# A change to a kernel

A Trainium2 kernel in Tile. Each change is traced through the code before it is run; then its result is given, and at the end why.

## The inputs

From the reference program:

~~~python
D_MODEL = 1024
BATCH = 1
SEQ = 256
DEPTH = 1
GRID_W = 64
CTX_LEN = 256
RET_HEADS = 8
RET_QK_DIM = 64
RET_V_DIM = 128
RET_QK_WIDTH = RET_HEADS * RET_QK_DIM
RET_V_WIDTH = RET_HEADS * RET_V_DIM
CHUNK = 128
ROPE_BASE = 10000.0
FOURIER_GROUPS = 4
FOURIER_GROUP_DIM = 128
FOURIER_WIDTH = FOURIER_GROUPS * FOURIER_GROUP_DIM
Q_OFF = 0
K_OFF = Q_OFF + RET_QK_WIDTH
V_OFF = K_OFF + RET_QK_WIDTH
G_OFF = V_OFF + RET_V_WIDTH
F_OFF = G_OFF + RET_V_WIDTH
IN_COLS = F_OFF + FOURIER_WIDTH
N_BRANCHES = 2
FFN_DIM = 2816
CONV_W = 3
N_MOD = 6
EPS = 1e-6
CHUNK_2 = 64
RMS_EPS = 1e-6
RW_HEADS = 8
RW_HEAD_DIM = 64
RW_WIDTH = RW_HEADS * RW_HEAD_DIM
RW_DECAY_LORA = 64
RW_AAA_LORA = 64
RW_GATE_LORA = 128
RW_GN_EPS = 64e-5
ML_HEADS = 4
ML_HEAD_DIM = 128
ML_WIDTH = ML_HEADS * ML_HEAD_DIM
ML_CONV = 4
ML_NORM_EPS = 1e-5
N_BRANCH = 2
PEER_HEADS = 8
PEER_KEYS = 128
PEER_EXPERTS = PEER_KEYS * PEER_KEYS
PEER_QDIM = 256
PEER_HALF = PEER_QDIM // 2
PEER_TOPK = 16
def setup_inputs(seed=0):
    out = dict(first_inputs(seed))
    for name, value in second_inputs(seed + 1).items():
        if name != "x":
            out[name + "_2"] = value
    return out
def setup_inputs(seed=0):
    import zlib
    import numpy as np
    out = dict(_drawn_inputs(seed))
    spreads = {}
    factors = {'b_mod': 2.731,
     'b_branch_gate': 36.556,
     'conv_b': 6.423,
     'norm1_g_2': 2.767,
     'rw_a0_2': 3.164,
     'rw_k_k_2': 64.0,
     'rw_k_a_2': 4.749,
     'rw_gn_w_2': 41.584,
     'rw_gn_b_2': 41.92,
     'ml_conv_q_b_2': 59.304,
     'ml_conv_k_b_2': 63.312,
     'ml_b_i_2': 64.0,
     'ml_norm_w_2': 39.84,
     'gate_b_2': 7.488,
     'norm2_g_2': 25.536,
     'final_g_2': 7.718}
    for name, (base, spread) in spreads.items():
        noise = np.random.default_rng([zlib.crc32(name.encode()), seed]).standard_normal(out[name].shape)
        drawn = base * np.exp(spread * noise) if base else spread * noise
        out[name] = __import__('jax').numpy.asarray(drawn.astype(out[name].dtype))
    for name, factor in factors.items():
        out[name] = (out[name] * factor).astype(out[name].dtype)
    return out
~~~

## The kernel

This version passes the check below. Parts that the changes do not touch are left out, as marked.

~~~python
import math
from contextlib import ExitStack
import numpy as np
import concourse.bass as bass
import concourse.tile as tile
from concourse import mybir
from concourse._compat import with_exitstack
F32 = mybir.dt.float32
F32R = mybir.dt.float32r
BF16 = mybir.dt.bfloat16
U32 = mybir.dt.uint32
AF = mybir.ActivationFunctionType
ALU = mybir.AluOpType
AX = mybir.AxisListType
PSUM = bass.MemoryType.PSUM
P = 128
T = 256
D = 1024
KT = D // P
NB = T // P
RH = 8
FFN = 2816
NUP = 11
TOPK = 16
PH = 8
NUPS = (11, 11, 11, 11)
EPS = 1e-6
def _blob(parts):
    cols, off, arrs = {}, 0, []
    for name, a in parts:
        a = np.asarray(a, np.float32)
        full = np.zeros((P, int(np.prod(a.shape[1:]))), np.float32)
        full[: a.shape[0]] = a.reshape(a.shape[0], -1)
        cols[name] = (off, a.shape)
        off += full.shape[1]
        arrs.append(full)
    return np.ascontiguousarray(np.concatenate(arrs, axis=1)), cols
def _consts1():
# ... lines 39 to 57 left out
    _DFT = np.ascontiguousarray(np.concatenate([dl[:P], dl[P:], dd], axis=1).astype(np.float32))
    c = np.arange(384)[None, :] - 128 - p[:, None]
    lk = p[:, None] + 128 * np.arange(2)[None, :]
    return [
        ("rot", rot), ("cos", cos), ("sin", sin),
        ("toepa", np.maximum(c, 0)), ("toepb", np.maximum(-c, 0)),
        ("ip1", np.tile(t + 1, (P, 1))), ("rev", np.tile(T - t, (P, 1))),
        ("wl", np.stack([255 - lk, lk], axis=1)),
    ]
def _consts2():
    p = np.arange(P)
    t = np.arange(T)
    same = (p[:, None] // 64) == (p[None, :] // 64)
# ... lines 71 to 88 left out
    return [
# ... lines 90 to 94 left out
        ("reset", np.tile((t % 64 != 0), (P, 1))),
        ("causal", p[:, None] <= p[None, :]),
    ]
def _cols(v):
    return np.asarray(v).reshape(-1, P).T
def _vec1(i):
    parts = [
        ("bmod", _cols(i["b_mod"][0])), ("n1w", _cols(i["norm1_w"][0])), ("n2w", _cols(i["norm2_w"][0])),
        ("fnw", _cols(i["final_norm_w"])), ("bbg", _cols(i["b_branch_gate"][0])),
        ("cw", np.stack([_cols(i["conv_w"][0, j]) for j in range(3)], axis=1)),
        ("cb", _cols(i["conv_b"][0])),
        ("dfp", _cols(np.repeat(i["ret_decay_f"][0], 64))), ("dbp", _cols(np.repeat(i["ret_decay_b"][0], 64))),
        ("dfr", np.broadcast_to(i["ret_decay_f"][0], (P, 8))), ("dbr", np.broadcast_to(i["ret_decay_b"][0], (P, 8))),
        ("cv", np.stack([_cols(i["c"][0]), _cols(i["c_ctx"])], axis=2)),
    ]
    return parts
def _vec2(i):
    g = lambda n: i[n + "_2"][0]
    parts = [
        ("n1g", _cols(g("norm1_g"))), ("mu", _cols(g("rw_mu"))), ("w0", _cols(g("rw_w0"))),
        ("a0", _cols(g("rw_a0"))), ("kk", _cols(g("rw_k_k"))), ("ka", _cols(g("rw_k_a"))),
        ("rk", _cols(g("rw_r_k").reshape(-1))), ("gnw", _cols(g("rw_gn_w"))), ("gnb", _cols(g("rw_gn_b"))),
        ("cqw", np.stack([_cols(g("ml_conv_q_w")[j]) for j in range(4)], axis=1)), ("cqb", _cols(g("ml_conv_q_b"))),
        ("ckw", np.stack([_cols(g("ml_conv_k_w")[j]) for j in range(4)], axis=1)), ("ckb", _cols(g("ml_conv_k_b"))),
        ("mnw", _cols(g("ml_norm_w"))), ("gb", _cols(g("gate_b"))), ("n2g", _cols(g("norm2_g"))),
        ("bi", g("ml_b_i").reshape(4, 1)), ("bf", g("ml_b_f").reshape(4, 1)),
    ]
    return parts
def _chunks(w, width=512):
    k, n = w.shape
    return np.ascontiguousarray(w.reshape(k // P, P, n // width, width).transpose(2, 1, 0, 3))
def _layout(i):
# ... lines 127 to 130 left out
    io = np.ascontiguousarray(np.stack([np.eye(P), np.ones((P, P)), np.ones((P, P)), np.tile(np.arange(P), (P, 1))], axis=1).astype(np.float32))
# ... lines 132 to 134 left out
                          for j in range(NUP)], axis=1)
    w2 = i["w_in_2"][0]
    a = {
        "xt": ft(i["x"][0]), "ct": ft(i["ctx"][0]),
        "vec1": v1, "con1": k1, "cv2": v2, "io": io, "dft": _DFT,
        "lora": np.ascontiguousarray(np.concatenate(
            [np.concatenate([i["rw_w_up_2"][0], i["rw_a_up_2"][0]], axis=0), i["rw_g_up_2"][0]], axis=1)),
        "wmod": _chunks(i["w_mod"][0]), "win": _chunks(i["w_in"][0]),
        "wro": _chunks(i["w_ret_out"][0]), "wfo": _chunks(i["w_four_out"][0]),
        "wbg": _chunks(i["w_branch_gate"][0]), "wo": _chunks(i["w_out"][0]),
        "wup": _chunks(wup),
        "wdn": np.ascontiguousarray(i["w_down"][0].reshape(NUP, 2, P, D).transpose(0, 2, 1, 3)),
        "wrw": _chunks(w2[:, :1536]), "wlo": _chunks(w2[:, 1536:1792], 256),
        "wml": _chunks(w2[:, 1792:3840]), "wif": _chunks(w2[:, 3840:3848], 8), "wg2": _chunks(w2[:, 3848:]),
        "prw": _chunks(i["p_rw_2"][0]), "pml": _chunks(i["p_ml_2"][0]), "wo2": _chunks(i["w_out_2"][0]),
        "wq": _chunks(i["peer_w_q_2"][0]),
        "skt": np.ascontiguousarray(i["peer_sub_keys_2"][0].reshape(16, P, P).transpose(2, 0, 1)),
        "put": np.ascontiguousarray(i["peer_u_2"][0].reshape(P, P, KT, P).transpose(0, 3, 2, 1)),
        "pv": np.ascontiguousarray(i["peer_v_2"][0].reshape(P, P, D)),
        "fg": np.ascontiguousarray(i["final_g_2"].reshape(1, D)),
    }
    return a, (v1c, k1c), v2c
class _Slots:
    def __init__(self, pool, classes):
        self.pool = pool
        self.classes = sorted(classes)
        self.free_ = {c: [f"s{c}_{i}" for i in range(n)] for c, n in classes}
        self.at = {}
    def __call__(self, shape, name, dt=F32):
        n = int(np.prod(shape[1:])) * 4
        c = next(c for c, _ in self.classes if c >= n)
        tag = self.free_[c].pop(0)
        t = self.pool.tile(shape, dt, tag=tag, name=name)
        self.at[name] = (c, tag)
        return t
    def free(self, *names):
        for n in names:
            c, tag = self.at.pop(n)
            self.free_[c].append(tag)
class _Builder:
    def __init__(self, tc, a, v1c, v2c, out, dbg):
        self.tc, self.nc, self.a, self.out, self.dbg = tc, tc.nc, a, out, dbg
        self.v1c, self.v2c = v1c, v2c
        self.beside = None
    def dump(self, name, ap):
        if self.dbg is not None and name in self.dbg:
            self.nc.sync.dma_start(self.dbg[name], ap)
    def ps(self, name, dt=F32):
        return self.pp.tile([P, 512], dt, tag="b", name=name, bufs=4)
    def psd(self, name):
        return self.pp.tile([P, 512], F32, tag="d", name=name, bufs=4)
    def tmp(self, shape, name, dt=F32):
        n = int(np.prod(shape[1:]))
        tag, bufs = next(x for x in (("t1", 6), ("t2", 4)) if int(x[0][1:]) * 256 >= n)
        return self.tp.tile(shape, dt, tag=tag, name=name, bufs=bufs)
    def split(self, src, h, l):
        self.nc.scalar.copy(h, src)
        self.nc.vector.tensor_sub(l, src, h.bitcast(F32))
    def weights(self, src, n=512, kts=2):
        nc = self.nc
        w = kts * n
        v = lambda t: t[:, :w].rearrange("p (k n) -> p k n", k=kts)
        wf = v(self.wp.tile([P, 1024], F32, tag="wf", name="wf", bufs=4))
        wh = v(self.wp.tile([P, 1024], F32R, tag="wh", name="wh", bufs=3))
        wl = v(self.wp.tile([P, 1024], F32R, tag="wl", name="wl", bufs=3))
        nc.sync.dma_start(wf, src)
        self.split(wf, wh, wl)
        return wh, wl
    def mm_b(self, ps, w, xs, k0, kts, c0, start, stop):
        nc, (xh, xl), (wh, wl) = self.nc, xs, w
        for k in range(kts):
            s, e = start and k == 0, stop and k == kts - 1
            p, q = wh[:, k, c0:c0 + P], wl[:, k, c0:c0 + P]
            nc.tensor.matmul(ps, p, xh[:, k0 + k, :], start=s, stop=False, skip_group_check=True)
            nc.tensor.matmul(ps, p, xl[:, k0 + k, :], start=False, stop=False, skip_group_check=True)
            nc.tensor.matmul(ps, q, xh[:, k0 + k, :], start=False, stop=e, skip_group_check=True)
    def mm_a(self, ps, w, xs, k0, kts, b, n, start, stop):
        nc, (xh, xl), (wh, wl) = self.nc, xs, w
        for k in range(kts):
            s, e = start and k == 0, stop and k == kts - 1
            x, y = xh[:, k0 + k, b * P:(b + 1) * P], xl[:, k0 + k, b * P:(b + 1) * P]
            nc.tensor.matmul(ps, x, wh[:, k, :n], start=s, stop=False)
            nc.tensor.matmul(ps, x, wl[:, k, :n], start=False, stop=False)
            nc.tensor.matmul(ps, y, wh[:, k, :n], start=False, stop=e)
    def lin(self, src, kts, n, bs=(), as_=()):
        pb = [[self.psd("psb").rearrange("p (a t) -> p a t", a=2) for _ in range(n // 256)] for _ in bs]
        pa = [[self.psd("psa") for _ in range(NB)] for _ in as_]
        st = min(1024 // n, kts)
        for k0 in range(0, kts, st):
            w = self.weights(src[:, k0:k0 + st], n, st)
            if self.beside is not None:
                self.beside()
            s, e = k0 == 0, k0 + st == kts
            for (x, _), pl in zip(bs, pb):
                for i in range(n // P):
                    self.mm_b(pl[i // 2][:, i % 2], w, x, k0, st, i * P, s and i % 2 == 0, e)
            for (x, _), pl in zip(as_, pa):
                for b in range(NB):
                    self.mm_a(pl[b][:, :n], w, x, k0, st, b, n, s, e)
        for (_, f), pl in zip(bs, pb):
            for i, ps in enumerate(pl):
                f(ps, 2 * i)
        for (_, f), pl in zip(as_, pa):
            for b, ps in enumerate(pl):
                f(ps[:, :n], b)
    def rstd(self, xt):
        nc = self.nc
        ps = self.psd("pss")
        for k in range(KT):
            sq = self.tmp([P, T], "sq")
            nc.scalar.activation(sq, xt[:, k], AF.Square)
            nc.tensor.matmul(ps[:, :T], self.ones, sq, start=k == 0, stop=k == KT - 1)
        r = self.tmp([P, T], "rstd")
        nc.scalar.activation(r, ps[:, :T], AF.Sqrt, bias=self.eps, scale=1.0 / D)
        nc.vector.reciprocal(r, r)
        return r
    def normed(self, xt, r, mul, add, name):
        nc, S = self.nc, self.S
        if name == "hx":
            h, l = (self.hp.tile([P, KT, T], F32R, tag=i, name=name + i) for i in "hl")
        else:
            h, l = (S([P, KT, T], name + i, F32R) for i in "hl")
        for k in range(KT):
            t = self.tmp([P, T], "nt")
            nc.vector.tensor_mul(t, xt[:, k], r)
            if add is None:
                nc.vector.tensor_scalar(t, t, mul[:, k:k + 1], None, op0=ALU.mult)
            else:
                nc.vector.tensor_scalar(t, t, mul[:, k:k + 1], add[:, k:k + 1], op0=ALU.mult, op1=ALU.add)
            self.split(t, h[:, k], l[:, k])
        return h, l
    def blob(self, src, cols, name, tag, width):
        t = self.cp.tile([P, width], F32, tag=tag, name=name)
        self.nc.sync.dma_start(t[:, :src.shape[1]], src)
        def get(n):
            o, shp = cols[n]
            w = int(np.prod(shp[1:]))
            ap = t[:shp[0], o:o + w]
            if len(shp) == 3:
                ap = ap.rearrange("p (a b) -> p a b", a=shp[1])
            return ap
        return get
    def block1(self, xt):
        nc, tc, a, S = self.nc, self.tc, self.a, self.S
        V = self.V1
        xct = S([P, KT, T], "xct")
        nc.sync.dma_start(xct, a["ct"])
        ident, ones = self.ident, self.ones
        cp = self.gp
        cs = cp.tile([P, KT, 2], F32, name="cs")
        nc.scalar.activation(cs, V("cv"), AF.Silu)
        mod = cp.tile([P, 48], F32, name="mod")
        modc = cp.tile([P, 16], F32, name="modc")
        def mod_load(j, k0):
            wf = self.wp.tile([P, 1024], F32, tag="wf", name="wf", bufs=4).rearrange("p (k n) -> p k n", k=2)
            nc.sync.dma_start(wf, a["wmod"][j][:, k0:k0 + 2])
            return wf
        def mod_pe(j):
            ps = self.ps("psm")
            for k0 in range(0, KT, 2):
                wf = mod_load(j, k0)
                for k in range(2):
                    nc.tensor.matmul(ps[:2], cs[:, k0 + k, :], wf[:, k, :], start=k0 + k == 0, stop=k0 + k == KT - 1)
            row = self.tmp([2, 512], "mrow")
            nc.scalar.copy(row, ps[:2])
            pt = self.ps("pst").rearrange("p (n c) -> p n c", c=2)
            for n in range(4):
                nc.tensor.transpose(pt[:, n, :], row[:, n * P:(n + 1) * P], ident[:2, :2])
            b = V("bmod")[:, 4 * j:4 * j + 4]
            nc.vector.tensor_add(mod[:, 4 * j:4 * j + 4], pt[:, :4, 0], b)
            nc.vector.tensor_add(modc[:, 4 * j:4 * j + 4], pt[:, :4, 1], b)
        def mod_dve(j):
            acc = self.tmp([P, 512], "macc")
            for k0 in range(0, KT, 2):
                wf = mod_load(j, k0)
                for k in range(2):
                    if k0 + k == 0:
                        nc.vector.tensor_scalar(acc, wf[:, k], cs[:, 0, 0:1], None, op0=ALU.mult)
                    else:
                        nc.vector.scalar_tensor_tensor(acc, wf[:, k], cs[:, k0 + k, 0:1], acc, op0=ALU.mult, op1=ALU.add)
            pt = self.ps("pst")
            for n in range(4):
                nc.tensor.matmul(pt[:, n:n + 1], acc[:, n * P:(n + 1) * P], ones[:, 0:1], start=True, stop=True)
            nc.vector.tensor_add(mod[:, 4 * j:4 * j + 4], pt[:, :4], V("bmod")[:, 4 * j:4 * j + 4])
        for j in range(4):
            mod_pe(j)
        self.C1 = C = self.blob(a["con1"], self.v1c[1], "con1", "blob", self.wid)
        m1 = cp.tile([P, 2, KT], F32, name="m1")
        nc.vector.scalar_tensor_tensor(m1[:, 0], mod[:, 8:16], 1.0, V("n1w"), op0=ALU.add, op1=ALU.mult)
        nc.vector.scalar_tensor_tensor(m1[:, 1], modc[:, 8:16], 1.0, V("n1w"), op0=ALU.add, op1=ALU.mult)
        r = self.rstd(xt)
        rc = self.rstd(xct)
        hx = self.normed(xt, r, m1[:, 0], mod[:, 0:8], "hx")
        hc = self.normed(xct, rc, m1[:, 1], modc[:, 0:8], "hc")
        S.free("xct")
        lgp = cp.tile([P, 2, 4], F32, name="lgp")
        lgr = cp.tile([P, 2, 8], F32, name="lgr")
        for i, (s, d) in enumerate((("dfp", "dfr"), ("dbp", "dbr"))):
            nc.scalar.activation(lgp[:, i], V(s), AF.Exp)
            nc.scalar.activation(lgr[:, i], V(d), AF.Exp)
        nc.vector.tensor_scalar(lgp, lgp, -1.0, None, op0=ALU.mult)
        nc.vector.tensor_scalar(lgr, lgr, -1.0, None, op0=ALU.mult)
        wl = C("wl")
        wctx = cp.tile([P, 2, 2, 8], F32, name="wctx")
        for i in range(2):
            for b in range(2):
                t = self.tmp([P, 8], "wct")
                nc.vector.tensor_scalar(t, lgr[:, i], wl[:, i, b:b + 1], None, op0=ALU.mult)
                nc.scalar.activation(wctx[:, i, b], t, AF.Exp)
        kt = S([P, 4, T], "kt")
        kw = S([P, 2, 2, 512], "kw")
        def rope(dst, scale):
            def consume(ps, n0):
                s = self.tmp([P, 2, T], "rs")
                nc.scalar.activation(s, ps, AF.Copy, scale=scale)
                pr = self.ps("psr").rearrange("p (a t) -> p a t", a=2)
                for i in range(2):
                    nc.tensor.matmul(pr[:, i], C("rot"), s[:, i], start=True, stop=True)
                u = self.tmp([P, 2, T], "ru")
                nc.vector.tensor_mul(u, pr, C("sin")[:, None, :].to_broadcast([P, 2, T]))
                d = dst[:, n0:n0 + 2]
                nc.vector.tensor_mul(d, s, C("cos")[:, None, :].to_broadcast([P, 2, T]))
                nc.vector.tensor_add(d, d, u)
            return consume
        def kctx(ps, b):
            ps = ps.rearrange("p (h d) -> p h d", h=8)
            for i in range(2):
                nc.vector.tensor_mul(kw[:, i, b].rearrange("p (h d) -> p h d", h=8), ps,
                                     wctx[:, i, b, :, None].to_broadcast([P, 8, 64]))
        self.lin(a["win"][1], KT, 512, bs=[(hx, rope(kt, 1.0))], as_=[(hc, kctx)])
        qt = S([P, 4, T], "qt")
        self.lin(a["win"][0], KT, 512, bs=[(hx, rope(qt, 0.125))])
        v = S([P, 2, D], "v")
        vc = S([P, 2, D], "vc")
        for j in range(2):
            def copy_to(dst, j=j):
                def f(ps, b):
                    nc.scalar.copy(dst[:, b, j * 512:(j + 1) * 512], ps)
                return f
            self.lin(a["win"][2 + j], KT, 512, as_=[(hc, copy_to(vc)), (hx, copy_to(v))])
        S.free("hch", "hcl")
        st = S([P, 2, 4, P], "st")
        for i in range(2):
            ps = self.ps("psst").rearrange("p (a e) -> p a e", a=4)
            for h in range(RH):
                for b in range(2):
                    nc.tensor.matmul(ps[64 * (h % 2):64 * (h % 2) + 64, h // 2, :], kw[:, i, b, h * 64:(h + 1) * 64],
                                     vc[:, b, h * P:(h + 1) * P], start=b == 0, stop=b == 1)
            nc.scalar.copy(st[:, i], ps)
        S.free("kw", "vc")
        self.dump("qt", qt)
        self.dump("kt", kt)
        self.dump("st", st)
        stat = cp.tile([P, 2, RH, 2], F32, name="stat")
        o = S([P, 2, D], "o")
        for h in range(RH):
            rows = slice(64 * (h % 2), 64 * (h % 2) + 64)
            if h % 2 == 0:
                qd = self.tmp([P, 2, T], "qd")
                for i, n in enumerate(("ip1", "rev")):
                    nc.scalar.activation(qd[:, i], C(n), AF.Exp, scale=lgp[:, i, h // 2:h // 2 + 1])
                    nc.vector.tensor_mul(qd[:, i], qd[:, i], qt[:, h // 2])
            e = self.tmp([P, 384], "toe")
            nc.vector.tensor_scalar(e, C("toepb"), lgr[:, 1, h:h + 1], None, op0=ALU.mult)
            nc.vector.scalar_tensor_tensor(e, C("toepa"), lgr[:, 0, h:h + 1], e, op0=ALU.mult, op1=ALU.add)
            nc.scalar.activation(e, e, AF.Exp)
            nc.vector.tensor_add(e[:, 128:256], e[:, 128:256], ident)
            ps = self.ps("pssc").rearrange("p (a t) -> p a t", a=2)
            pt = self.tmp([P, 2, T], "pt")
            for j in range(2):
                nc.tensor.matmul(ps[:, j], kt[rows, h // 2, j * P:(j + 1) * P], qt[rows, h // 2, :], start=True, stop=True)
                nc.vector.tensor_mul(pt[:, j], ps[:, j], e[:, 128:384] if j == 0 else e[:, 0:256])
            po = self.ps("pso")
            for b in range(2):
                q = po[:, b * P:(b + 1) * P]
                for j in range(2):
                    nc.tensor.matmul(q, pt[:, j, b * P:(b + 1) * P], v[:, j, h * P:(h + 1) * P], start=j == 0, stop=False)
                for i in range(2):
                    nc.tensor.matmul(q, qd[rows, i, b * P:(b + 1) * P], st[rows, i, h // 2, :], start=False, stop=i == 1)
            for b in range(2):
                bs = self.tmp([P, 6], "bs")
                nc.vector.bn_stats(bs, po[:, b * P:(b + 1) * P])
                nc.vector.bn_aggr(stat[:, b, h], bs)
            nc.scalar.copy(o[:, :, h * P:(h + 1) * P], po[:, :256].rearrange("p (b e) -> p b e", b=2))
        self.dump("o", o)
        gs = S([P, 2, D], "gs")
        for j in range(2):
            def silu(ps, b, j=j):
                nc.scalar.activation(gs[:, b, j * 512:(j + 1) * 512], ps, AF.Silu)
            self.lin(a["win"][4 + j], KT, 512, as_=[(hx, silu)])
            mod_dve(4 + j)
        f = S([P, 2, 512], "f")
        def fcopy(ps, b):
            nc.scalar.copy(f[:, b], ps)
        self.lin(a["win"][6], KT, 512, as_=[(hx, fcopy)])
        mod_dve(10)
        mod_dve(11)
        gr = S([P, KT, T], "gr")
        gf = S([P, KT, T], "gf")
        for j in range(4):
            def gates(ps, n0, j=j):
                for i in range(2):
                    n = 4 * j + n0 + i
                    nc.scalar.activation((gr if n < 8 else gf)[:, n % 8], ps[:, i], AF.Sigmoid, bias=V("bbg")[:, n:n + 1])
            self.lin(a["wbg"][j], KT, 512, bs=[(hx, gates)])
            mod_dve(6 + j)
        foh = S([P, 4, T], "foh", F32R)
        fol = S([P, 4, T], "fol", F32R)
        dl = self.wp.tile([P, 1024], F32, tag="wf", name="dl", bufs=4)
        nc.sync.dma_start(dl, a["dft"][:, :1024])
        dl = dl.rearrange("p (b t) -> p b t", b=2)
        dd = self.tmp([P, 256], "dd")
        nc.sync.dma_start(dd, a["dft"][:, 1024:])
        for g in range(4):
            ps = self.ps("psf")
            for b in range(2):
                nc.tensor.matmul(ps, f[:, b, g * P:(g + 1) * P], dl[:, b, :], start=b == 0, stop=b == 1)
            s = self.tmp([P, 2, T], "fs")
            nc.scalar.copy(s, ps.rearrange("p (a t) -> p a t", a=2))
            pz = self.ps("psz")
            for i in range(2):
                nc.tensor.matmul(pz[:, :T], dd[:, i * P:(i + 1) * P], s[:, i], start=i == 0, stop=i == 1)
            self.split(pz[:, :T], foh[:, g], fol[:, g])
        S.free("f")
        S.free("v", "kt", "qt", "st")
        rs = cp.tile([P, 2, RH], F32, name="rs8")
        nc.scalar.activation(rs, stat[:, :, :, 1], AF.Sqrt, bias=self.eps)
        nc.vector.reciprocal(rs, rs)
        for b in range(2):
            for h in range(RH):
                hs = slice(h * P, (h + 1) * P)
                nc.vector.tensor_scalar(o[:, b, hs], o[:, b, hs], stat[:, b, h, 0:1], rs[:, b, h:h + 1],
                                        op0=ALU.subtract, op1=ALU.mult)
            nc.vector.tensor_mul(o[:, b], o[:, b], gs[:, b])
        roh, rol = (self.hp.tile([P, KT, T], F32R, tag=i, name="ro" + i) for i in "hl")
        for b in range(2):
            for q in range(2):
                pt = self.ps("pstr").rearrange("p (a t) -> p a t", a=4)
                for i in range(4):
                    nc.tensor.transpose(pt[:, i], o[:, b, (4 * q + i) * P:(4 * q + i + 1) * P], ident)
                self.split(pt, roh[:, 4 * q:4 * q + 4, b * P:(b + 1) * P], rol[:, 4 * q:4 * q + 4, b * P:(b + 1) * P])
        S.free("gs", "o")
        mh, ml = self.merge(gr, gf, (a["wro"], KT, (roh, rol)), (a["wfo"], 4, (foh, fol)))
        S.free("foh", "fol", "gr", "gf")
        for j in range(2):
            def yout(ps, n0, j=j):
                for i in range(2):
                    n = 4 * j + n0 + i
                    nc.vector.scalar_tensor_tensor(xt[:, n], ps[:, i], mod[:, 16 + n:17 + n], xt[:, n], op0=ALU.mult, op1=ALU.add)
            self.lin(a["wo"][j], KT, 512, bs=[((mh, ml), yout)])
        S.free("mh", "ml")
        self.dump("x1", xt)
        m2 = cp.tile([P, KT], F32, name="m2")
        nc.vector.scalar_tensor_tensor(m2, mod[:, 32:40], 1.0, V("n2w"), op0=ALU.add, op1=ALU.mult)
        r = self.rstd(xt)
        h2 = self.normed(xt, r, m2, mod[:, 24:32], "hx")
        cw, cb = V("cw"), V("cb")
        acc = [self.ps("acc").rearrange("p (a t) -> p a t", a=2) for _ in range(4)]
        def down(j, fh, fl):
            for k in range(2):
                w = self.weights(a["wdn"][j][:, k:k + 1], D, 1)
                for n in range(8):
                    self.mm_b(acc[n // 2][:, n % 2], w, (fh[:, k:k + 1], fl[:, k:k + 1]), 0, 1, n * P,
                              j == 0 and k == 0 and n % 2 == 0, j == NUP - 1 and k == 1)
        late = None
        for j in range(NUP):
            act = {}
            def conv(ps, n0, j=j):
                cv = self.tmp([P, 2, T], "cv")
                for i in range(2):
                    n = (0 if n0 == 0 else 22) + 2 * j + i
                    nc.scalar.activation(cv[:, i], ps[:, i], AF.Identity, bias=cb[:, n:n + 1], scale=cw[:, 1, n:n + 1])
                    nc.vector.scalar_tensor_tensor(cv[:, i, 1:], ps[:, i, :T - 1], cw[:, 0, n:n + 1], cv[:, i, 1:], op0=ALU.mult, op1=ALU.add)
                    nc.vector.scalar_tensor_tensor(cv[:, i, :T - 1], ps[:, i, 1:], cw[:, 2, n:n + 1], cv[:, i, :T - 1], op0=ALU.mult, op1=ALU.add)
                act[n0] = cv
            self.lin(a["wup"][j], KT, 512, bs=[(h2, conv)])
            nc.scalar.activation(act[0], act[0], AF.Gelu_apprx_tanh)
            nc.vector.tensor_mul(act[0], act[0], act[2])
            fh = S([P, 2, T], "fh%d" % j, F32R)
            fl = S([P, 2, T], "fl%d" % j, F32R)
            self.split(act[0], fh, fl)
            if j:
                down(j - 1, *late)
                S.free("fh%d" % (j - 1), "fl%d" % (j - 1))
            late = (fh, fl)
        down(NUP - 1, *late)
        S.free("fh%d" % (NUP - 1), "fl%d" % (NUP - 1))
        for n in range(8):
            nc.vector.scalar_tensor_tensor(xt[:, n], acc[n // 2][:, n % 2], mod[:, 40 + n:41 + n], xt[:, n], op0=ALU.mult, op1=ALU.add)
        self.dump("mod", mod)
        self.dump("x2", xt)
        r = self.rstd(xt)
        for k in range(KT):
            nc.vector.tensor_mul(xt[:, k], xt[:, k], r)
            nc.vector.tensor_scalar(xt[:, k], xt[:, k], V("fnw")[:, k:k + 1], None, op0=ALU.mult)
        self.dump("x3", xt)
    def merge(self, gr, gf, one, two):
        nc, S = self.nc, self.S
        for j in range(2):
            def first(ps, n0, j=j):
                n = 4 * j + n0
                nc.vector.tensor_mul(gf[:, n:n + 2], ps, gf[:, n:n + 2])
            self.lin(two[0][j], two[1], 512, bs=[(two[2], first)])
        mh = S([P, KT, T], "mh", F32R)
        ml = S([P, KT, T], "ml", F32R)
        for j in range(2):
            def second(ps, n0, j=j):
                n = 4 * j + n0
                nc.vector.tensor_mul(gr[:, n:n + 2], ps, gr[:, n:n + 2])
                nc.vector.tensor_add(gr[:, n:n + 2], gr[:, n:n + 2], gf[:, n:n + 2])
                self.split(gr[:, n:n + 2], mh[:, n:n + 2], ml[:, n:n + 2])
            self.lin(one[0][j], one[1], 512, bs=[(one[2], second)])
        return mh, ml
    def block2(self, xt, C, V):
        nc, tc, a, S = self.nc, self.tc, self.a, self.S
        r = self.rstd(xt)
        hx = self.normed(xt, r, V("n1g"), None, "hx")
        pre = {}
        def early():
            for n in ("mq", "mk", "og"):
                pre[n] = S([P, 4, T], n)
            for n in ("gr", "gf"):
                pre[n] = S([P, KT, T], n)
        self.early, self.pre = early, pre
        rho, gc = self.ml_gates(hx, C, V)
        yr = self.rwkv(hx, C, V)
        ym = self.mlstm(hx, C, V, rho, gc)
        gr, gf = pre["gr"], pre["gf"]
        for j in range(4):
            def gates(ps, n0, j=j):
                for i in range(2):
                    n = 4 * j + n0 + i
                    nc.scalar.activation((gr if n < 8 else gf)[:, n % 8], ps[:, i], AF.Sigmoid, bias=V("gb")[:, n:n + 1])
            self.lin(a["wg2"][j], KT, 512, bs=[(hx, gates)])
        mh, ml = self.merge(gr, gf, (a["prw"], 4, yr), (a["pml"], 4, ym))
        S.free("yrh", "yrl", "ymh", "yml", "gr", "gf")
        for j in range(2):
            def yout(ps, n0, j=j):
                n = 4 * j + n0
                nc.vector.tensor_add(xt[:, n:n + 2], ps, xt[:, n:n + 2])
            self.lin(a["wo2"][j], KT, 512, bs=[((mh, ml), yout)])
        S.free("mh", "ml")
        self.dump("x4", xt)
    def rwkv(self, hx, C, V):
        nc, tc, a, S = self.nc, self.tc, self.a, self.S
        ident, rp = self.ident, self.gp
        omu = rp.tile([P, 14], F32, name="omu")
        nc.vector.tensor_scalar(omu, V("mu"), -1.0, 1.0, op0=ALU.mult, op1=ALU.add)
        def shift(dst, m0):
            def consume(ps, n0):
                for i in range(2):
                    d, m = dst[:, n0 + i], m0 + n0 + i
                    nc.scalar.activation(d, ps[:, i], AF.Copy, scale=omu[:, m:m + 1])
                    nc.vector.scalar_tensor_tensor(d[:, 1:], ps[:, i, :T - 1], V("mu")[:, m:m + 1], d[:, 1:], op0=ALU.mult, op1=ALU.add)
            return consume
        zl = self.tmp([P, 2, T], "zl")
        self.lin(a["wlo"][0], KT, 256, bs=[(hx, shift(zl, 12))])
        self.early()
        zk = S([P, 4, T], "zk")
        self.lin(a["wrw"][1], KT, 512, bs=[(hx, shift(zk, 4))])
        zr = S([P, 4, T], "zr")
        self.lin(a["wrw"][0], KT, 512, bs=[(hx, shift(zr, 0))])
        zv = S([P, 4, T], "zv")
        self.lin(a["wrw"][2], KT, 512, bs=[(hx, shift(zv, 8))])
        lora = self.wp.tile([P, 1024], F32, tag="wf", name="lora", bufs=4)
        nc.sync.dma_start(lora, a["lora"])
        nc.scalar.activation(zl[:64, 0], zl[:64, 0], AF.Tanh)
        nc.scalar.activation(zl[:, 1], zl[:, 1], AF.Sigmoid)
        lw = S([P, 4, T], "lw")
        at = S([P, 4, T], "at")
        gt = S([P, 4, T], "grw")
        for n in range(4):
            cs = slice(n * P, (n + 1) * P)
            ps = self.ps("psl")
            nc.tensor.matmul(ps[:, :T], lora[:64, cs], zl[:64, 0], start=True, stop=True)
            nc.scalar.activation(lw[:, n], ps[:, :T], AF.Sigmoid, bias=V("w0")[:, n:n + 1])
            ps = self.ps("psl")
            nc.tensor.matmul(ps[:, :T], lora[64:, cs], zl[64:, 0], start=True, stop=True)
            nc.scalar.activation(at[:, n], ps[:, :T], AF.Sigmoid, bias=V("a0")[:, n:n + 1])
            ps = self.ps("psl")
            nc.tensor.matmul(ps[:, :T], lora[:, 512 + n * P:512 + (n + 1) * P], zl[:, 1], start=True, stop=True)
            nc.scalar.copy(gt[:, n], ps[:, :T])
        kk = S([P, 4, T], "kkn")
        pn = self.ps("psn")
        for n in range(4):
            nc.vector.tensor_scalar(kk[:, n], zk[:, n], V("kk")[:, n:n + 1], None, op0=ALU.mult)
            sq = self.tmp([P, T], "sqk")
            nc.scalar.activation(sq, kk[:, n], AF.Square)
            nc.tensor.matmul(pn[:8, :T], C("hs")[:, n], sq, start=n == 0, stop=n == 3)
        nr = self.tmp([8, T], "nr")
        nc.scalar.activation(nr, pn[:8, :T], AF.Sqrt)
        nc.vector.tensor_scalar(nr, nr, 1e-12, None, op0=ALU.max)
        nc.vector.reciprocal(nr, nr)
        kr = S([P, 4, 2, 2, P], "kr")
        bt = S([P, 4, T], "bt")
        bon = S([P, 4, T], "bon")
        oka = rp.tile([P, 4], F32, name="oka")
        nc.vector.tensor_scalar(oka, V("ka"), -1.0, 1.0, op0=ALU.mult, op1=ALU.add)
        pend = rp.tile([P, 4, 4], F32, name="pend")
        sp = lambda x: x.rearrange("p (b t) -> p b t", b=2)
        for n in range(4):
            nc.vector.tensor_scalar(lw[:, n], lw[:, n], -math.exp(-0.5), None, op0=ALU.mult)
            cl = self.tmp([P, T], "cl")
            nc.vector.tensor_tensor_scan(cl, C("reset"), lw[:, n], 0.0, op0=ALU.mult, op1=ALU.add)
            pm = self.tmp([P, T], "pm")
            nc.vector.tensor_sub(pm, cl, lw[:, n])
            nc.scalar.activation(pm, pm, AF.Exp)
            pd = self.tmp([P, T], "pd")
            nc.scalar.activation(pd, cl, AF.Exp)
            nc.scalar.activation(cl, cl, AF.Exp, scale=-1.0)
            nc.vector.tensor_copy(pend[:, n], pd.rearrange("p (c t) -> p c t", c=4)[:, :, 63])
            ps = self.ps("psn")
            nc.tensor.matmul(ps[:, :T], C("hst")[:, n], nr, start=True, stop=True)
            nc.vector.tensor_mul(kk[:, n], kk[:, n], ps[:, :T])
            nc.vector.tensor_mul(kr[:, n, :, 0], sp(kk[:, n]), sp(pm))
            nc.vector.tensor_mul(kr[:, n, :, 1], sp(zr[:, n]), sp(pd))
            nc.vector.tensor_mul(bt[:, n], kk[:, n], at[:, n])
            nc.vector.tensor_mul(bt[:, n], bt[:, n], cl)
            nc.vector.tensor_scalar(at[:, n], at[:, n], V("ka")[:, n:n + 1], oka[:, n:n + 1], op0=ALU.mult, op1=ALU.add)
            nc.vector.tensor_mul(zk[:, n], zk[:, n], at[:, n])
            sq = self.tmp([P, T], "sqb")
            nc.vector.scalar_tensor_tensor(sq, zr[:, n], V("rk")[:, n:n + 1], zk[:, n], op0=ALU.mult, op1=ALU.mult)
            ps = self.ps("psbo")
            nc.tensor.matmul(ps[:, :T], C("bones"), sq, start=True, stop=True)
            nc.vector.tensor_mul(bon[:, n], ps[:, :T], zv[:, n])
            nc.vector.tensor_mul(zk[:, n], zk[:, n], cl)
        S.free("lw", "at", "kkn", "zr")
        rm = C("rwmask").rearrange("p a t -> p (a t)")
        zs = [self.cp.tile([P, 4, 64], F32, name="zs%d" % i) for i in range(4)]
        nc.vector.memset(zs[0], 0.0)
        yt = S([P, 4, T], "yt")
        for b in range(2):
            bs = slice(b * P, (b + 1) * P)
            tm = {}
            for name, src in (("b", bt), ("k", zk), ("v", zv), ("q", None)):
                d = S([P, 4, P], "tm" + name)
                ps = self.ps("pstm").rearrange("p (a t) -> p a t", a=4)
                for n in range(4):
                    nc.tensor.transpose(ps[:, n], kr[:, n, b, 0] if src is None else src[:, n, bs], ident)
                nc.scalar.copy(d, ps)
                tm[name] = d.rearrange("p n d -> p (n d)")
            mts = [S([P, 4, 4, P], "mt%d" % i) for i in range(2)]
            mt = lambda h, i: mts[h // 4][:, h % 4, i]
            rt = S([P, RH, P], "rt")
            tt = S([P, RH, P], "tt")
            for h in range(RH):
                rows = slice(64 * (h % 2), 64 * (h % 2) + 64)
                ps = self.ps("psmt")
                rhs = kr[rows, h // 2, b].rearrange("p a t -> p (a t)")
                nc.tensor.matmul(ps[:, :256], bt[rows, h // 2, bs], rhs, start=True, stop=True)
                nc.tensor.matmul(ps[:, 256:], zk[rows, h // 2, bs], rhs, start=True, stop=True)
                nc.vector.tensor_mul(mts[h // 4][:, h % 4].rearrange("p (c a) t -> p c (a t)", c=2), ps.rearrange("p (c a) -> p c a", c=2),
                                     rm[:, None, :].to_broadcast([P, 2, 256]))
            idb = ident[:, None, :].to_broadcast([P, 4, P])
            for g in range(2):
                ys = slice(4 * g, 4 * g + 4)
                nc.vector.tensor_mul(rt[:, ys], mts[g][:, :, 0], C("lev1t")[:, None, :].to_broadcast([P, 4, P]))
                nc.vector.tensor_sub(rt[:, ys], idb, rt[:, ys])
                ps = self.ps("pstt").rearrange("p (a t) -> p a t", a=4)
                for y in range(4):
                    nc.tensor.transpose(ps[:, y], rt[:, 4 * g + y], ident)
                nc.scalar.copy(tt[:, ys], ps)
# ... lines 697 to 787 left out
    def ml_gates(self, hx, C, V):
        nc, a = self.nc, self.a
        ident, mp = self.ident, self.gp
        wif = self.cp.tile([P, KT, 8], F32, name="wif")
        nc.sync.dma_start(wif, a["wif"][0])
        ps = self.ps("psi")
# ... lines 794 to 812 left out
        rho = mp.tile([4, T], F32, name="rho")
# ... lines 814 to 816 left out
        gc = mp.tile([P, 2, 2, 4], F32, name="gc")
        ps = self.ps("psgc").rearrange("p (a c) -> p a c", c=4)
# ... lines 819 to 824 left out
    def mlstm(self, hx, C, V, rho, gc):
# ... lines 826 to 829 left out
            def consume(ps, n0):
                for i in range(2):
                    n = n0 + i
                    d = dst[:, n]
                    nc.scalar.activation(d, ps[:, i], AF.Identity, bias=V(bias)[:, n:n + 1], scale=V(w)[:, 3, n:n + 1])
                    for j in range(3):
                        o = 3 - j
                        nc.vector.scalar_tensor_tensor(d[:, o:], ps[:, i, :T - o], V(w)[:, j, n:n + 1], d[:, o:], op0=ALU.mult, op1=ALU.add)
                d = dst[:, n0:n0 + 2]
                nc.scalar.activation(d, d, AF.Silu)
                if scale is not None:
                    nc.vector.tensor_scalar(d, d, scale, None, op0=ALU.mult)
# ... lines 842 to 844 left out
        va = self.cp.tile([P, 2, 4, P + 1], F32, name="va")
        nc.vector.memset(va[:, :, :, P:], 1.0)
        def vcopy(ps, b):
            nc.scalar.copy(va[:, b, :, :P], ps.rearrange("p (h d) -> p h d", h=4))
        self.lin(a["wml"][2], KT, 512, as_=[(hx, vcopy)])
        og = self.pre["og"]
        def osig(ps, n0):
            nc.scalar.activation(og[:, n0:n0 + 2], ps, AF.Sigmoid)
        self.lin(a["wml"][3], KT, 512, bs=[(hx, osig)])
        num = S([P, 2, 4, P], "num")
        den = mp.tile([P, 2, 4], F32, name="den")
        stat = mp.tile([P, 2, 4, 2], F32, name="mstat")
        for h in range(4):
# ... lines 858 to 860 left out
            for s in range(2):
# ... lines 862 to 868 left out
                nc.tensor.matmul(ps[:, :n], kt[:, h, t0:t0 + P], qt[:, h, t0:], start=True, stop=True)
                pt = self.tmp([P, T], "mpt")
                nc.vector.tensor_mul(pt[:, :n], ps[:, :n], e[:, :n])
                pts.append(pt)
            for b in range(2):
                po = self.ps("psmo")
# ... lines 875 to 883 left out
        vr = mp.tile([P, 2, 4], F32, name="vr")
# ... lines 885 to 904 left out
    def residual(self, xt):
        nc = self.nc
        self.acc = [[self.ps("acc") for _ in range(2)] for _ in range(NB)]
        for b in range(NB):
            for k in range(KT):
                nc.tensor.matmul(self.acc[b][k // 4][:, k % 4 * P:(k % 4 + 1) * P], xt[:, k, b * P:(b + 1) * P], self.ident,
                                 start=k % 4 == 0, stop=False, skip_group_check=True)
    def k2(self, shape, name, dt=F32):
        return self.kp.tile(shape, dt, tag="k", name=name, bufs=6)
    def ksm(self, shape, name, dt=F32):
        return self.kp.tile(shape, dt, tag="m", name=name, bufs=8)
# ... lines 916 to 918 left out
        def best(v, i, x):
            nc.vector.max(v[:, 0:8], x)
            nc.vector.max_index(i[:, 0:8], v[:, 0:8], x)
            nc.vector.match_replace(x, v[:, 0:8], x, neg)
            nc.vector.max(v[:, 8:16], x)
            nc.vector.max_index(i[:, 8:16], v[:, 8:16], x)
# ... lines 925 to 962 left out
    def experts(self, th, tl):
        nc, a, kp = self.nc, self.a, self.kp
        ident, iota = self.ident, self.iota
        W = self.bp.tile([P, P, T], F32, name="W")
        self.pick = [kp.tile([P, 3, PH, TOPK], F32, tag="pick", name="pick%d" % b, bufs=3) for b in range(NB)]
# ... lines 968 to 971 left out
        def settle(keep=0):
            while len(late) > keep:
                late.pop(0)()
        def put(ps):
            n, t0 = self.n, 4 * self.m
            if t0 < T:
                nc.scalar.activation(W[:, n:n + 2, t0:], ps[:, :, t0:], AF.Gelu)
            if t0:
                g = self.k2([P, 2, T], "g")[:, :, :t0]
                nc.scalar.activation(g, ps[:, :, :t0], AF.Gelu)
                nc.vector.tensor_mul(W[:, n:n + 2, :t0], W[:, n:n + 2, :t0], g)
            self.n += 2
        def up(between=None):
# ... lines 985 to 990 left out
            if n % 2 == 0:
                self.ups = self.psd("psu").rearrange("p (a t) -> p a t", a=2)
            ps = self.ups
            self.mm_b(ps[:, n % 2], w, (th, tl), 0, KT, 0, n % 2 == 0, True)
            if n % 2:
                late.append(lambda: put(ps))
        def onehot(m):
            p = pt[4 * m // P]
            ts = slice(4 * m % P, 4 * m % P + 4)
            q1 = self.k2([P, 4, P], "q1")
            q2 = self.k2([P, 4, P], "q2")
            for i in range(4):
                t = 4 * m % P + i
                nc.vector.tensor_scalar(q1[:, i], iota, p[:, 0, t:t + 1], p[:, 2, t:t + 1], op0=ALU.is_equal, op1=ALU.mult)
            nc.vector.tensor_tensor(q2, iota[:, None, :].to_broadcast([P, 4, P]), p[:, 1, ts, None].to_broadcast([P, 4, P]), op=ALU.is_equal)
            return q1, q2
        def gates(q1, q2):
            ps = self.psd("psg").rearrange("p (a t) -> p a t", a=4)
            for i in range(4):
                nc.tensor.matmul(ps[:, i], q2[:, i], q1[:, i], start=True, stop=True)
            def put():
                n, t0 = self.n, 4 * self.m
                v = W[:, :, t0:t0 + 4].rearrange("p i t -> p t i")
                if n:
                    nc.vector.tensor_mul(v[:, :, :n], ps[:, :, :n], v[:, :, :n])
                if n < P:
                    nc.scalar.copy(v[:, :, n:], ps[:, :, n:])
                self.m += 1
            return put
        todo = []
        def beside():
            while todo:
                if next(todo[0], 0) is None:
                    return
                todo.pop(0)
        for j in range(4):
            def cq(ps, n0):
                nc.scalar.copy(q[n0 // 2], ps)
# ... lines 1029 to 1034 left out
            sk = self.wp.tile([P, 1024], F32, tag="wf", name="sk", bufs=4)[:, :512].rearrange("p (a t) -> p a t", a=4)
            nc.sync.dma_start(sk, a["skt"][:, 4 * j:4 * j + 4])
            for b in range(NB):
                ps = self.psd("psco").rearrange("p (a t) -> p a t", a=4)
                for i in range(4):
                    nc.tensor.matmul(ps[:, i], q[i // 2][:, i % 2, b * P:(b + 1) * P], sk[:, i], start=True, stop=True)
# ... lines 1041 to 1045 left out
        while todo:
            up(beside)
        pt = []
        for b in range(NB):
            ps = self.psd("pspt").rearrange("p (a t) -> p a t", a=4)
            for i in range(3):
                nc.tensor.transpose(ps[:, i], self.pick[b][:, i].rearrange("p h k -> p (h k)"), ident)
            pt.append(kp.tile([P, 3, P], F32, tag="pick", name="pickt%d" % b, bufs=3))
            nc.scalar.copy(pt[b], ps[:, :3])
        G = T // 4
        left = P - self.un
        q = onehot(0)
        for m in range(G):
            def step(m=m):
                nonlocal q
                r, q = q, onehot(m + 1) if m + 1 < G else None
                settle()
                late.append(gates(*r))
# ... lines 1064 to 1081 left out
        fg = self.wp.tile([P, 1024], F32, tag="wf", name="fg", bufs=4)
# ... lines 1083 to 1097 left out
def tile_blocks(ctx, tc, a, v1c, v2c, out, dbg=None):
    nc = tc.nc
    k = _Builder(tc, a, v1c, v2c, out, dbg)
    gp = k.gp = ctx.enter_context(tc.tile_pool(name="g", bufs=1))
    k.hp = ctx.enter_context(tc.tile_pool(name="h", bufs=1))
    k.wp = ctx.enter_context(tc.tile_pool(name="wp", bufs=1))
    k.pp = ctx.enter_context(tc.tile_pool(name="pp", bufs=1, space=PSUM))
    for n, v in (("eps", EPS), ("eps_gn", 64e-5), ("eps_ml", 1e-5)):
        t = gp.tile([P, 1], F32, name=n)
        nc.vector.memset(t, v)
        setattr(k, n, t)
    io = gp.tile([P, 4, P], F32, name="io")
# ... lines 1110 to 1112 left out
    with ExitStack() as c0:
        k.cp = c0.enter_context(tc.tile_pool(name="cb", bufs=1))
        k.S = _Slots(c0.enter_context(tc.tile_pool(name="s", bufs=1)), [(2048, 7), (4096, 12), (8192, 6)])
        k.tp = c0.enter_context(tc.tile_pool(name="t", bufs=1))
# ... lines 1117 to 1122 left out
        C = V = k.blob(a["cv2"], v2c, "cv2", "blob", wid)
# ... lines 1124 to 1126 left out
    with ExitStack() as c1:
        k.bp = c1.enter_context(tc.tile_pool(name="w", bufs=1))
        k.kp = c1.enter_context(tc.tile_pool(name="k", bufs=1))
        k.experts(th, tl)
def kernel(**inputs):
    import concourse.bacc as _bacc
    from concourse.bass_utils import run_bass_kernel_spmd as _run
    nc = _bacc.Bacc("TRN2", target_bir_lowering=False, num_devices=1)
    arrays, v1c, v2c = _layout(inputs)
    aps = {n: nc.dram_tensor(f"in_{n}_dram", v.shape, mybir.dt.from_np(v.dtype), kind="ExternalInput").ap()
           for n, v in arrays.items()}
    out = nc.dram_tensor("out_0_dram", (1, T, D), F32, kind="ExternalOutput").ap()
    with tile.TileContext(nc) as tc:
        tile_blocks(tc, aps, v1c, v2c, out)
    r = _run(nc, [{f"in_{n}_dram": v for n, v in arrays.items()}], core_ids=[0])
    return r.results[0]["out_0_dram"]
~~~

## The check

Each version is built for the chip and then run in the instruction-level simulator with its race detector on. The run must end, and the outputs must be finite and agree with the reference within bounds. A version can fail by a data race, a semaphore race, a deadlock, NaN or inf, wrong values, a read of memory that it has not written, or a refusal by the build. The simulator fills memory that was never written with NaN and refuses most reads of bytes that still belong to an earlier tile. Tile gives a tile its slot at its first write; tiles of one tag take their slots in the order in which the code first writes them, while other ready work may be reordered; a deadlock over slots is found when the kernel is built.

## Change 1, to the kernel above

~~~diff
--- before.py
+++ after.py
@@ -427,8 +427,6 @@
         def fcopy(ps, b):
             nc.scalar.copy(f[:, b], ps)
         self.lin(a["win"][6], KT, 512, as_=[(hx, fcopy)])
-        mod_dve(10)
-        mod_dve(11)
         gr = S([P, KT, T], "gr")
         gf = S([P, KT, T], "gf")
         for j in range(4):
@@ -437,7 +435,8 @@
                     n = 4 * j + n0 + i
                     nc.scalar.activation((gr if n < 8 else gf)[:, n % 8], ps[:, i], AF.Sigmoid, bias=V("bbg")[:, n:n + 1])
             self.lin(a["wbg"][j], KT, 512, bs=[(hx, gates)])
-            mod_dve(6 + j)
+            if j in (0, 3):
+                mod_dve(6 + (j > 0))
         foh = S([P, 4, T], "foh", F32R)
         fol = S([P, 4, T], "fol", F32R)
         dl = self.wp.tile([P, 1024], F32, tag="wf", name="dl", bufs=4)
@@ -481,6 +480,7 @@
                 for i in range(2):
                     n = 4 * j + n0 + i
                     nc.vector.scalar_tensor_tensor(xt[:, n], ps[:, i], mod[:, 16 + n:17 + n], xt[:, n], op0=ALU.mult, op1=ALU.add)
+            mod_dve(8 + j)
             self.lin(a["wo"][j], KT, 512, bs=[((mh, ml), yout)])
         S.free("mh", "ml")
         self.dump("x1", xt)
@@ -513,6 +513,8 @@
             fh = S([P, 2, T], "fh%d" % j, F32R)
             fl = S([P, 2, T], "fl%d" % j, F32R)
             self.split(act[0], fh, fl)
+            if j in (3, 6):
+                mod_dve(10 + (j > 3))
             if j:
                 down(j - 1, *late)
                 S.free("fh%d" % (j - 1), "fl%d" % (j - 1))
~~~

### Trace

1. The diff, hunk by hunk.
- Hunk 1 removes `mod_dve(10)` and `mod_dve(11)` after the `win[6]` projection. They write `mod[:, 40:48]`.
- Hunk 2: the gate loop calls `mod_dve(6)` at j=0 and `mod_dve(7)` at j=3, in place of 6..9.
- Hunk 3 adds `mod_dve(8 + j)` before each `wo[j]` projection: `mod[:, 32:40]`.
- Hunk 4 adds `mod_dve(10)` at j=3 and `mod_dve(11)` at j=6 inside the FFN loop.
- Each call takes one `macc` [128,512] in tag `t2` (bufs 4), four `wf` tiles (bufs 4), one `pst` from `self.ps` (PSUM tag `b`, bufs 4). No semaphores are written by hand.

2. Is every column of `mod` written before its first read? `6 + (j > 0)` gives 6, 7; `8 + j` gives 8, 9; `10 + (j > 3)` gives 10, 11. With 4 and 5 unchanged, chunks 4..11 each run once. `yout` reads `mod[:, 16 + n]`, columns 16..23, from chunks 4, 5. `m2` reads 32:40 (chunks 8, 9) after the `wo` loop. `normed` reads 24:32 (chunks 6, 7). The final loop reads 40..47 after the FFN loop. All writes precede their reads in code order.

3. Hunks 1 and 2, slots. In the gate loop, tag `b` has no long-lived tile: `po` was last read in the head loop. `lin` uses tag `d`. Each `pst` is freed by its own `tensor_add`. The removed calls wrote only their own tiles and `mod` columns. Fewer calls here lowers the demand.

4. Hunk 3, slots. Tag `b` before the `wo` loop last held `pstr`, consumed by `split`. `macc` in `t2` is consumed by the four matmuls into `pst`. `mod_dve` touches neither `xt` nor `mh`, `ml`. Is `acc` live yet? Its first write is in `down`, after `h2`, which depends on `m2`, which depends on these two `pst` being read. No conflict arises.

5. Hunk 4, tag `b`. Who holds the four slots during the FFN loop?
`acc = [self.ps("acc")... for _ in range(4)]` makes four tiles of tag `b`, bufs 4, each [128,512] fp32, one 2 KiB bank per partition.
First writes are in `down`: `self.mm_b(acc[n // 2][:, n % 2], ...)` for n = 0..7, which touches acc[0..3].
- j=0: `if j:` false, no `down`; no `acc` written.
- j=1: `down(0)` writes acc[0], acc[1], acc[2], acc[3]. All four slots of `b` are taken.
- j=2: `down(1)` accumulates onto them.
- j=3: `mod_dve(10)` runs `pt = self.ps("pst")` and writes `pt[:, n:n + 1]` by matmul. This is a fifth tile of tag `b`, first written after the four `acc` in code order, so it gets its slot after them.
- j=6: `mod_dve(11)` asks for another.

6. When is an `acc` slot released? At its last reader, after `down(10)`:
`scalar_tensor_tensor(xt[:, n], acc[n // 2][:, n % 2], mod[:, 40 + n:41 + n], xt[:, n], ...)`.
- acc[0]: n=0, 1, reading mod columns 40, 41.
- acc[1]: n=2, 3, columns 42, 43.
- acc[2]: n=4, 5, columns 44, 45.
- acc[3]: n=6, 7, columns 46, 47.
Columns 40..43 are written by `tensor_add(mod[:, 4 * j:4 * j + 4], pt[:, :4], ...)` of chunk 10; columns 44..47 by that of chunk 11.

7. Can reordering break the wait? Suppose all `down` matmuls up to `down(10)` move ahead of the `pst` matmuls. acc[0] and acc[1] still need chunk 10's `pst`; acc[2] and acc[3] need chunk 11's `pst`. Each `pst` needs a slot of `b`, and all four slots belong to `acc` tiles whose release needs a `pst`. Can `pst` be written before the `acc` tiles, since its inputs are ready early? Tiles of one tag are first written in code order, so no. The cycle is closed through data dependencies: `pst` waits for an `acc` release, the release waits for the `mod` column, the column waits for `pst`.

8. Remaining places. The stuck `macc` tiles hold up to two of four `t2` slots that `cv` also uses, two per trip; this can only stall further. The `wf` loads are consumed by the VectorE chain in order. Operands are SBUF for the matmuls and one PSUM input for `tensor_add`, all legal. No new tag or tile size appears, so space does not grow. The creation of `ones` lies in lines left out and does not bear on the cycle.

9. Weighing. Coverage of `mod` is complete and hunks 1 to 3 close. Hunk 4 asks for a fifth tile in PSUM tag `b` while four accumulators hold it, and those wait for that tile's result. This holds on every schedule and should be found at build time as a deadlock over slots, before any value is computed.

Verdict before the run: it deadlocks (chance of passing: 2 in 100).

### Result

The version deadlocked.

~~~text
DeadlockException: Deadlock detected!
Tile pst_3628 (needed by I-3629, InstMatmult from kernel.py::317) is waiting for a slot of tag 'b' of pool 'pp' (bufs=4); all of that tag's slots are held by acc_2919, acc_2920, acc_2921, acc_2922.
Tile wh_5476 (needed by I-5479, InstTensorCopy from kernel.py::191) is waiting for a slot of tag 'wh' (without tag= or offset=, a tile's tag is its name) of pool 'wp' (bufs=3); all of that tag's slots are held by wh_5374, wh_5404, wh_5446.
Tile wf_5606 (needed by I-5609, InstDMACopy from kernel.py::200) is waiting for a slot of tag 'wf' (without tag= or offset=, a tile's tag is its name) of pool 'wp' (bufs=4); all of that tag's slots are held by wf_5475, wf_5505, wf_5535, wf_5576.
If the tiles on a line above must be live at the same time, raise bufs= for their tag or give some of them another tag.
  line 1141, in kernel: with tile.TileContext(nc) as tc:
~~~

## Trying a fix

Steps 5 to 7 found this fault: `pst_3628` is the `pst` of `mod_dve(10)`, and `acc_2919` to `acc_2922` are the four accumulators. The `wh` and `wf` lines are work stalled behind it. `mod_dve` needs a PSUM slot outside tag `b`; tag `d` recycles.

~~~diff
--- before.py
+++ after.py
@@ -313,5 +313,5 @@
                     else:
                         nc.vector.scalar_tensor_tensor(acc, wf[:, k], cs[:, k0 + k, 0:1], acc, op0=ALU.mult, op1=ALU.add)
-            pt = self.ps("pst")
+            pt = self.psd("pst")
             for n in range(4):
                 nc.tensor.matmul(pt[:, n:n + 1], acc[:, n * P:(n + 1) * P], ones[:, 0:1], start=True, stop=True)
~~~

`psd` gives the same one-bank fp32 shape, so PSUM space stays unchanged. At every call of `mod_dve` the preceding `lin` tiles of tag `d` have their readers earlier in code, and `tensor_add` frees `pst` before later `lin` tiles need its slot. Tag `b` then serves only `acc` in the FFN loop. The remaining risk is contention in `t2` between `macc` and `cv`: two `cv` plus one `macc` stay within four slots. Chance of passing: 94 in 100.

The patched version passed the check.

The run confirms that tag `d` takes `pst` without a deadlock; the patched version was not run on a chip. The patch cures the fault and keeps all four hunks, none proven alone. All eight `mod_dve` calls now share four slots with the `lin` tiles. "needs a PSUM slot outside tag `b`" is too strong: by the code, both late calls could instead stand at j=0, before `acc` is written, though that was not run.

## Why change 1 failed

The deciding rule is Tile's: a slot is given at the first write, in code order within a tag, and it is free again only after the tile's last use. Before the change, all eight `mod_dve` calls came before any `acc` write, so `self.ps("pst")` was safe there. In tag `d`, `conv` frees the `psb` tiles without needing `mod[:, 40:48]`.

On a chip. The build stops while the instructions are being ordered, so no program exists and nothing reaches a chip.

The trace in hindsight. Steps 5 to 7 decided it, and they hold. The result settles the doubt of step 7: reordering did not free a slot. Step 8 guessed at further stalls on `t2`; the message lists `wh` and `wf` instead and does not name `t2`. The patched version keeps `macc` in `t2` at the same places and passed, so that pressure is no fault there. Step 8 set aside `ones`, whose lines are left out, and the verdict did not rest on it.

To carry over. When a helper call is moved between the first write and the last use of long-lived tiles, such as accumulators, count the live tiles of each tag the helper allocates from against `bufs`. Then check whether the last readers of the holders depend on the helper's result.
